# Transformer block with sliding-window and differential attention, gated merge and MLP

A Trainium2 kernel in Tile, and a series of changes to it. Each change is traced through the code, then its result is given.

The kernel normalizes 512 tokens of width 1024 with an adaptive scale and shift, then projects them with operands split into high and low F32R parts, three matmuls per product. The token statistics come from TensorE: `sums` accumulates squares in the `stat` columns of the PSUM bank `acc[6]`, and `rstd_start` reads one column per token tile. During this phase `man` keeps TensorE, VectorE, ScalarE and GpSimd in code order, and tile dependencies supply the semaphores between engines and DMAs. Later phases queue weight loads and projections in `units`, and `fill` runs them in pieces between the steps of the sliding-window and differential attention. The gated sliding-window branch is kept in `ta`, is merged with the gated differential branch, and passes through the MLP and a final normalization, with large SBUF tiles reusing slots by tag.

## The inputs

The reference program's inputs, by name, type and shape:

~~~text
x: float32 [1, 512, 1024]
c: float32 [1, 1024]
w_ada: float32 [1, 1024, 6144]
b_ada: float32 [1, 6144]
norm1_g: float32 [1, 1024]
w_in: float32 [1, 1024, 4352]
swa_sinks: float32 [1, 8]
diff_lambda: float32 [1, 4, 64]
diff_subln_g: float32 [1, 128]
w_branch_swa: float32 [1, 512, 1024]
w_branch_diff: float32 [1, 512, 1024]
w_out: float32 [1, 1024, 1024]
norm2_g: float32 [1, 1024]
w_up: float32 [1, 1024, 5632]
conv_w: float32 [1, 3, 2816]
conv_b: float32 [1, 2816]
w_down: float32 [1, 2816, 1024]
final_g: float32 [1024]
~~~

## The kernel

This version passes the check below. Parts that the changes do not touch are left out, as marked.

~~~python
from contextlib import ExitStack
import concourse.bass as bass
import concourse.tile as tile
from concourse import mybir
from concourse.masks import make_identity
from concourse._compat import with_exitstack
F32 = mybir.dt.float32
F32R = mybir.dt.float32r
AF = mybir.ActivationFunctionType
ALU = mybir.AluOpType
PSUM = bass.MemoryType.PSUM
P = 128
D = 1024
S = 512
KT = D // P
NT = S // P
DFF = 2816
FT = DFF // P
EPS = 1e-6
NEG = -1e30
LAM_INIT = 0.2
SWA_PAIRS = 4
DIFF_HEADS = 4
WB = 3
HP = 100000
ST = 6
ADA_EVERY = 7
ADA_EASY = 20
ADA_START = 16
G1_AT = 12
STAT_LAG = 10
NORM_LAG = 16
SWA_FILL = (0, 3, 6, 2, 2, 2, 2, 3)
DIFF_FILL = (3, 2, 4, 2)
NCOL = 161
TILE_QA, TILE_QD, TILE_KD, TILE_GA, TILE_GD = -2, 2, 6, 10, 18
# ... lines 37 to 56 left out
):
# ... lines 58 to 60 left out
    def pool(name, bufs=1, space=None, stack=ctx):
        kw = {} if space is None else {"space": space}
        return stack.enter_context(tc.tile_pool(name=name, bufs=bufs, reuse_waits="tile", **kw))
# ... lines 64 to 67 left out
    def bank(tag, bufs, shape, name, dt=F32):
        return ps.tile(shape, dt, tag=tag, bufs=bufs, name=name)
    def fbank(name):
        return bank("f", 2, [P, S], name)
    def sbank(name, shape=(P, S)):
        return bank("s", 3, list(shape), name)
    def tbank(name, shape=(P, S)):
        return bank("t", 2, list(shape), name)
    def vbank(name):
        return bank("v", 1, [P, S], name)
    def raw_tile(shape, name):
        return wp.tile(shape, F32, tag="raw", bufs=4, name=name)
    def split_pair(raw, shape, name):
        hi = wp.tile(shape, F32R, tag="whi", bufs=WB, name=name + "_h")
        lo = wp.tile(shape, F32R, tag="wlo", bufs=WB, name=name + "_l")
        split(hi, lo, raw)
        return hi, lo
    def split(hi, lo, src):
        nc.scalar.copy(hi, src)
        nc.vector.tensor_sub(lo, src, hi.bitcast(F32))
    def mm3(o, lh, ll, rh, rl, start, stop):
        nc.tensor.matmul(o, lh, rh, start=start, stop=False)
        nc.tensor.matmul(o, lh, rl, start=False, stop=False)
        nc.tensor.matmul(o, ll, rh, start=False, stop=stop)
    def mm3_rows(groups):
        for a, b, start, stop in ((0, 0, True, False), (0, 1, False, False), (1, 0, False, True)):
            for o, lhs, rhs in groups:
                nc.tensor.matmul(o, lhs[a], rhs[b], start=start, stop=stop)
    ident = cpool.tile([P, P], F32, name="ident")
    make_identity(nc, ident)
    ones = cpool.tile([P, P], F32, name="ones")
    nc.gpsimd.memset(ones, 1.0)
    warm = cpool.tile([P, 1], F32, name="warm")
    nc.vector.memset(warm, 0.0)
    nc.scalar.activation(warm, warm, AF.Exp)
    mhalf = cpool.tile([P, 4], F32, name="mhalf")
    nc.gpsimd.memset(mhalf, -0.5)
    cols = cpool.tile([P, NCOL], F32, name="cols")
# ... lines 106 to 109 left out
    sink = cpool.tile([P, 8], F32, name="sink")
    lamv = cpool.tile([P, 4, 64], F32, name="lamv")
    def rstd_start(ssq, n, d, wpool, plus=None):
        ms = wpool.tile([P, n], F32, tag="rs_a", bufs=3, name="ms")
        if plus is None:
            nc.vector.tensor_scalar(ms, ssq, 1.0 / d, EPS, ALU.mult, ALU.add)
        else:
            nc.vector.scalar_tensor_tensor(ms, ssq, 1.0 / d, plus, ALU.mult, ALU.add)
        r0 = wpool.tile([P, n], F32, tag="rs_c", bufs=3, name="r0")
        nc.gpsimd.tensor_tensor(r0, ms, mhalf[:, :n], ALU.pow)
        return ms, r0
    def rstd_end(dst, ms, r0, n, wpool):
        t = wpool.tile([P, n], F32, tag="rs_b", bufs=3, name="rt")
        if n == 1:
            nc.vector.scalar_tensor_tensor(t, r0, r0, ms, ALU.mult, ALU.mult)
        else:
            nc.vector.tensor_mul(t, r0, r0)
            nc.vector.tensor_mul(t, t, ms)
        nc.vector.scalar_tensor_tensor(dst, t, -3.0, r0, ALU.add, ALU.mult)
    def rstd_m2(dst, ssq, n, d, wpool, plus=None):
        rstd_end(dst, *rstd_start(ssq, n, d, wpool, plus), n, wpool)
    def parts_of(n):
        a = big.tile([P, 6, S], F32R, tag=f"h{n}A", name=f"hT{n}A")
        b = big.tile([P, 2, S], F32R, tag=f"h{n}B", name=f"hT{n}B")
        return [a[:, k] for k in range(6)] + [b[:, k] for k in range(2)]
    hTh, hTl = parts_of("h"), parts_of("l")
    p1 = ExitStack()
    pp = pool("p1", stack=p1)
    xT = big.tile([P, KT // 2, 2 * S], F32, tag="qa", name="xT")
    adaw, w0, wts = {}, {}, {}
    def load_ada(k):
        if k % 4 < 2:
            adaw[k] = big.tile([P, 2, D], F32, tag=("outh", "outl")[k % 4], name=f"adaw{k}")
        else:
            adaw[k] = pp.tile([P, 2, D], F32, tag="adaw", bufs=2, name=f"adaw{k}")
        for j in range(2):
            src = w_ada_t[(1 - j) * D + k * P : (1 - j) * D + (k + 1) * P, :] if k or j else w_ada_0
            nc.sync.dma_start(adaw[k][:, j], src)
    def load_w0(k):
        w0[k] = raw_tile([P, D], f"w0_{k}")
        nc.sync.dma_start(w0[k], w_first[k])
    def x_of(k):
        return xT[:, k // 2, k % 2 * S : k % 2 * S + S]
# ... lines 153 to 162 left out
    )
    acc = [sbank("aka"), sbank("aqa0"), sbank("aqa1"), fbank("av0"), fbank("av1"), vbank("ava"), tbank("av2"), tbank("av3")]
    FEATURES = {0: 0, 5: 1, 1: 2, 2: 3}
    TOKENS = {3: 0, 4: 1, 6: 2, 7: 3}
    man = ExitStack()
    man.enter_context(tc.manual_schedule(engines={nc.vector.engine, nc.scalar.engine, nc.tensor.engine, nc.gpsimd.engine}))
    def keep_warm(n):
        for i in range(n):
            nc.tensor.matmul(acc[5][:, :P], ones, ones, start=True, stop=True)
    keep_warm(10)
    cs = cpool.tile([P, 8], F32, name="cs")
# ... lines 174 to 177 left out
    csb = big.tile([P, D], F32, tag="row", name="csb")
    for hf in range(2):
        for k in range(4):
            nc.tensor.transpose(
                acc[hf][:, k * P : (k + 1) * P], cs[:, 4 * hf + k : 4 * hf + k + 1].to_broadcast([P, P]), ident
            )
    nc.vector.tensor_scalar_add(bsc1, bsc1, 1.0)
    nc.vector.tensor_scalar_mul(n1g, n1g, -0.5)
    nc.vector.tensor_scalar_mul(sublnc, sublnc, -0.5 * (1.0 - LAM_INIT))
    cb = cpool.tile([P, 8], F32, name="cb")
    nc.vector.tensor_mul(cb, bsc1, n1g)
    nc.vector.tensor_copy(csb[:, :S], acc[0])
    mods = {k: pp.tile([P, 16], F32, tag="mod", bufs=3, name=f"mod{k}") for k in range(KT)}
    def mod_rows(k, j):
        a = adaw[k][:, j]
        nc.vector.tensor_tensor_reduce(a, a, csb, 1.0, 0.0, ALU.mult, ALU.add, mods[k][:, 2 + j : 3 + j])
    def mod_end(k, sums):
        m = mods[k]
        nc.scalar.activation(m[:, 0:1], sums[0], AF.Identity, bias=cb[:, k : k + 1], scale=n1g[:, k : k + 1])
        nc.scalar.activation(m[:, 1:2], sums[1], AF.Identity, bias=bsh[:, k : k + 1])
    def split_hi(k):
        pl, nb = (wp, WB) if k % 2 == 0 else (pp, 2)
        wts[k] = [pl.tile([P, D], F32R, tag=g, bufs=nb, name=f"{g}0{k}") for g in ("whi", "wlo")]
        nc.scalar.copy(wts[k][0], w0[k])
    def split_lo(k):
        nc.vector.tensor_sub(wts[k][1], w0[k], wts[k][0].bitcast(F32))
    NB = 48
    def head_mod():
        for a in range(KT):
            nc.tensor.matmul(
                acc[3][:, :NB], adaw[0][:, 0, a * P : (a + 1) * P], cs[:, a : a + 1].to_broadcast([P, NB]),
                start=a == 0, stop=a == KT - 1,
            )
    stat = acc[6][:, : NT * NB].rearrange("p (t n) -> p t n", n=NB)
    zeros = pp.tile([P, NT * NB], F32, name="zeros")
    nc.gpsimd.memset(zeros, 0.0)
    keep_warm(2)
    nc.tensor.matmul(acc[6][:, : NT * NB], ones, zeros, start=True, stop=True)
    def sums(p):
        for t in range(NT):
            nc.tensor.matmul(
                stat[:, t], sqs[p][:, t * P : (t + 1) * P], ones[:, :NB], start=False, stop=True,
                skip_group_check=True,
            )
    sqs = [pp.tile([P, 2 * S], F32, tag="sq", bufs=4, name=f"sq{p}") for p in range(KT // 2)]
    for p in range(KT // 2):
        nc.scalar.activation(sqs[p], xT[:, p], AF.Square)
        if p == 1:
            nc.scalar.copy(csb[:, S:], acc[1])
        nc.vector.tensor_add(sqs[p][:, :S], sqs[p][:, :S], sqs[p][:, S:])
        sums(p)
    ms, r0 = rstd_start(stat[:, :, 0], NT, D, pp)
    head_mod()
    mod_rows(0, 1)
    rst = pp.tile([P, NT], F32, name="rst")
    rstd_end(rst, ms, r0, NT, pp)
    keep_warm(2)
    split_hi(0)
    mod_end(0, [acc[3][:, 0:1], mods[0][:, 3:4]])
    for t in range(NT):
        nc.tensor.transpose(acc[7][:, t * P : (t + 1) * P], rst[:, t : t + 1].to_broadcast([P, P]), ident)
    rstb = pp.tile([P, S], F32, name="rstb")
    hfs, tiles = {}, {}
    ALL = slice(0, S)
    def scale_x(k, sl=ALL):
        nc.vector.tensor_mul(x_of(k)[:, sl], x_of(k)[:, sl], (rstb if k else acc[7])[:, sl])
    def h_tile(k, which, sl=ALL):
        if k not in hfs:
            hfs[k] = pp.tile([P, S], F32, tag="hf", bufs=2, name=f"hf{k}")
        dst = (hTh[k], hfs[k])[which]
        tiles[k] = nc.scalar.activation(dst[:, sl], x_of(k)[:, sl], AF.Identity, bias=mods[k][:, 1:2], scale=mods[k][:, 0:1])
    def h_low(k):
        tiles[k, 0] = nc.vector.tensor_sub(hTl[k], hfs[k], hTh[k].bitcast(F32))
    def product(k, i, p):
        w, h = ((0, 0), (1, 0), (0, 1))[p]
        start, stop = k == 0 and p == 0, k == KT - 1 and p == 2
        ht = (hTh, hTl)[h][k]
        if i in FEATURES:
            c = FEATURES[i] * P
            nc.tensor.matmul(acc[i], wts[k][w][:, c : c + P], ht, start=start, stop=stop)
        else:
            t = TOKENS[i] * P
            nc.tensor.matmul(acc[i], ht[:, t : t + P], wts[k][w][:, S:], start=start, stop=stop)
    def mm_k(k, part):
        if k < KT - 1:
            for i in (3, 4, 6, 0, 1, 2, 5, 7) if k == 0 else range(8):
                product(k, i, part)
        elif part == 0:
            for i in range(8):
                product(k, i, 0)
        elif part == 1:
            for i in range(8):
                product(k, i, 1)
                product(k, i, 2)
    keep_warm(4)
    for sl in (slice(0, S // 2), slice(S // 2, S)):
        scale_x(0, sl)
        h_tile(0, 0, sl)
    h_tile(0, 1)
    nc.scalar.copy(rstb, acc[7])
    split_lo(0)
    h_low(0)
    for k in range(KT):
        n = k + 1
        mm_k(k, 0)
        if n < KT:
            split_hi(n)
            scale_x(n)
            mod_rows(n, 0)
            mod_rows(n, 1)
            mod_end(n, [mods[n][:, 2 + j : 3 + j] for j in range(2)])
            for x in range(2):
# ... lines 290 to 295 left out
    qsc = cpool.tile([P, 4], F32, name="qsc")
    for i in range(4):
        nc.gpsimd.memset(qsc[0:64, i : i + 1], 2.0 ** (i - 2))
        nc.gpsimd.memset(qsc[64:128, i : i + 1], 2.0 ** (i + 2))
    dsw = cpool.tile([P, 256], F32, name="dsw")
    nc.gpsimd.iota(dsw, [[1, 256]], base=-128, channel_multiplier=-1, allow_small_or_imprecise_dtypes=True)
    nc.gpsimd.affine_select(dsw, dsw, [[-1, 256]], ALU.is_ge, NEG, base=128, channel_multiplier=1)
    nc.gpsimd.affine_select(dsw, dsw, [[1, 256]], ALU.is_gt, NEG, base=0, channel_multiplier=-1)
    ddf = cpool.tile([P, 512], F32, name="ddf")
    nc.gpsimd.iota(ddf, [[1, 512]], base=-384, channel_multiplier=-1, allow_small_or_imprecise_dtypes=True)
    nc.gpsimd.affine_select(ddf, ddf, [[-1, 512]], ALU.is_ge, NEG, base=384, channel_multiplier=1)
    va = big.tile([P, 2, 4, 2 * P], F32R, tag="kvB", name="va")
    nc.gpsimd.memset(va.bitcast(F32), 0.0)
    man.close()
    p1.close()
    at = ExitStack()
    ap = pool("att", stack=at)
    qa = big.tile([P, 4, 2, S], F32R, tag="qa", name="qa")
    ka = big.tile([P, 2, S], F32R, tag="kvA", name="ka")
    outa = [big.tile([P, 4, S], F32R, tag=f"out{g}", name=f"outa{g}") for g in "hl"]
    def evac(hi, lo, src, scale=None):
        if scale is None:
            nc.scalar.copy(hi, src)
            nc.vector.tensor_sub(lo, src, hi.bitcast(F32))
        else:
            nc.scalar.activation(hi, src, AF.Copy, scale=scale)
            nc.vector.scalar_tensor_tensor(lo, src, scale, hi.bitcast(F32), ALU.mult, ALU.subtract)
    def evac_q(i):
        evac(qa[:, i, 0], qa[:, i, 1], acc6[i], qsc[:, i : i + 1])
    evac(ka[:, 0], ka[:, 1], acc[0])
    evac(qa[:, 0, 0], qa[:, 0, 1], acc[1], qsc[:, 0:1])
    vv = [big.tile([P, DIFF_HEADS, S], F32R, tag=f"vv{g}", name=f"vv{g}") for g in "hl"]
    vaT = big.tile([P, S], F32, tag="sq2", name="vaT")
    def keep_v(i):
        t = TOKENS[i] * P
        evac(*(v[:, :, t : t + P] for v in vv), acc[i].rearrange("p (h d) -> p h d", d=P))
    keep_v(3)
    evac(qa[:, 1, 0], qa[:, 1, 1], acc[2], qsc[:, 1:2])
    keep_v(4)
    nc.scalar.copy(vaT, acc[5])
    keep_v(6)
    keep_v(7)
    def turn_va():
        pv = tbank("pva")
        for t in range(NT):
            nc.tensor.transpose(pv[:, t * P : (t + 1) * P], vaT[:, t * P : (t + 1) * P], ident)
        pv3 = pv.rearrange("p (t d) -> p t d", t=NT)
        for a, cc in ((0, 0), (64, 192)):
            evac(va[:, 0, :, cc : cc + 64], va[:, 1, :, cc : cc + 64], pv3[:, :, a : a + 64])
    with tc.issue_after(tiles[KT - 1, 0].ins):
        nsink = cpool.tile([P, 8], F32, name="nsink")
        nc.vector.tensor_scalar_mul(nsink, sink, -1.0)
    def load_tile(n, name):
        r = raw_tile([P, KT, P], name)
        nc.sync.dma_start(r, w_tiles[n])
        return split_pair(r, [P, KT, P], name)
    man = ExitStack()
    man.enter_context(tc.manual_schedule(engines={nc.tensor.engine}))
    units, loaded, later = [], [], []
    current, tick = [], [0]
    def prefetch(most=2):
        while units and len(loaded) < most:
            load, run = units.pop(0)
            loaded.append((load(), run))
    def fill(n):
        for _ in range(n):
            if not current:
                prefetch(2 if tick[0] else 1)
                if loaded:
                    wts, run = loaded.pop(0)
                    current.append(run(wts))
                    if tick[0]:
                        prefetch()
            if tick[0] in (2, 7):
                prefetch(1 if tick[0] == 2 else 2)
            if current:
                try:
                    next(current[0])
                except StopIteration:
                    current.clear()
            for e in list(later):
                e[0] -= 1
                if e[0] <= 0:
                    later.remove(e)
                    e[1]()
            tick[0] += 1
            if tick[0] >= ADA_START and tick[0] % ADA_EVERY == 0:
                next(ada, None)
    def after(n, fn):
        later.append([n, fn])
    def steps(o, wts, rhs, nk, k0=0, cl=slice(0, P)):
        wh, wl = wts
        for k in range(nk):
# ... lines 389 to 394 left out
    def swa_scores(i, n0):
        if n0 == 0:
            c = pairs[i] = Pair()
            c.mx, c.nm, c.lsum, c.es = (
                ap.tile([P, 2, NT], F32, tag=t, bufs=2, name=f"{t}{i}") for t in ("mx", "nm", "lsum", "es")
            )
            c.sb = [ap.tile([P, 2, P], F32, tag="st0", bufs=2, name=f"st{i}_0")]
            c.sb += [ap.tile([P, 2, 256], F32, tag="st", bufs=ST, name=f"st{i}_{n}") for n in range(1, NT)]
            c.pT = []
        c = pairs[i]
        sps = [sbank(f"sw{i}_{n0}_{j}", (P, 2, 256)) for j in range(2)]
        for n in (n0, n0 + 1):
            w = P if n == 0 else 2 * P
            k0 = max(0, n - 1) * P
            qs, ks = slice(n * P, (n + 1) * P), slice(k0, k0 + w)
            mm3_rows([
                (
                    sps[j][:, n - n0, :w],
                    [qa[64 * j : 64 * j + 64, i, b, qs] for b in range(2)],
                    [ka[64 * j : 64 * j + 64, b, ks] for b in range(2)],
                )
                for j in range(2)
            ])
        for n in (n0, n0 + 1):
            w = P if n == 0 else 2 * P
            for j in range(2):
                with tc.high_priority(offset=HP):
                    c.last = nc.vector.tensor_tensor_reduce(
                        c.sb[n][:, j, :w], sps[j][:, n - n0, :w], dsw[:, 256 - w : 256], 1.0, -3e38, ALU.add, ALU.max,
                        c.mx[:, j, n : n + 1],
                    )
    def swa_softmax(i):
        with tc.high_priority(offset=HP):
            c = pairs[i]
            for j in range(2):
                h = i + 4 * j
# ... lines 431 to 443 left out
                    nc.vector.tensor_scalar_mul(c.sb[n][:, j, :w], c.sb[n][:, j, :w], c.lsum[:, j, n : n + 1])
    def swa_transpose(i, j):
        c = pairs[i]
        ph = ap.tile([P, 1024], F32R, tag="aTh", bufs=2, name=f"pTh{i}_{j}")
        pl = ap.tile([P, 1024], F32R, tag="aTl", bufs=2, name=f"pTl{i}_{j}")
        for b in range(2):
            wb = 512 if b == 0 else 384
            tp = tbank(f"tp{i}_{j}_{b}")
            for m in range(wb // P):
                kb, n = 2 * b + m // 2, 2 * b + m // 2 + m % 2
                off = (kb - max(0, n - 1)) * P
                nc.tensor.transpose(tp[:, m * P : (m + 1) * P], c.sb[n][:, j, off : off + P], ident)
            with tc.high_priority(offset=HP):
                evac(ph[:, b * 512 : b * 512 + wb], pl[:, b * 512 : b * 512 + wb], tp[:, :wb])
        c.pT.append((ph, pl))
    def swa_values(i):
        o = vbank(f"oa{i}")
        for j in range(2):
            ph, pl = pairs[i].pT[j]
            vs = slice(P * j, P * j + P)
            for kb in (0, 2, 1, 3):
                w = P if kb == 3 else 2 * P
                mm3(
                    o[:, kb * P : kb * P + w],
                    va[:, 0, kb, vs], va[:, 1, kb, vs],
                    ph[:, kb * 256 : kb * 256 + w], pl[:, kb * 256 : kb * 256 + w],
                    j == 0 and kb == 0, j == 1 and kb == 3,
                )
        evac(outa[0][:, i], outa[1][:, i], o)
    heads = {}
    def add_q(i):
        def q(wts):
            o = fbank(f"pqa{i}")
            yield from steps(o, wts, hT, KT)
            evac(qa[:, i, 0], qa[:, i, 1], o, qsc[:, i : i + 1])
        units.append((lambda: load_tile(TILE_QA + i, f"wqa{i}"), q))
    def add_head(h):
        def q(wts):
            t = heads[h] = ap.tile([P, 4, S], F32R, tag="qk", bufs=2, name=f"qk{h}")
            o = fbank(f"pq{h}")
            yield from steps(o, wts, hT, KT)
            evac(t[:, 0], t[:, 1], o, 2.0 ** (2 * h - 1))
        def k(wts):
            t = heads[h]
            o = fbank(f"pk{h}")
            yield from steps(o, wts, hT, KT)
            evac(t[:, 2], t[:, 3], o)
        for run, n in ((q, TILE_QD), (k, TILE_KD)):
            units.append((lambda n=n: load_tile(n + h, f"w{n}_{h}"), run))
    AW = 384
    def diff_scores(*ss):
# ... lines 495 to 511 left out
        for s, sps, w in ops:
            h, n = divmod(s, NT)
            mx = ap.tile([P, 2], F32, tag="dmx", bufs=3, name=f"dmx{h}_{n}")
            pm = []
            for m in range(2):
                st = ap.tile([P, w], F32, tag="st", bufs=ST, name=f"sd{h}_{n}_{m}")
# ... lines 518 to 523 left out
    def diff_softmax(s):
        with tc.high_priority(offset=HP):
# ... lines 526 to 528 left out
            lsum = ap.tile([P, 2], F32, tag="dls", bufs=3, name=f"dls{h}_{n}")
# ... lines 530 to 539 left out
    def diff_transpose(s):
        h, n = divmod(s, NT)
        if n == 0:
            aTs[h] = [ap.tile([P, 1664], F32R, tag=g, bufs=2, name=f"{g}{h}") for g in ("aTh", "aTl")]
# ... lines 544 to 549 left out
    def diff_values(h):
        aTh, aTl = aTs[h]
        o = vbank(f"od{h}")
        for k in range(NT):
            q0 = k * P
            mm3(
                o[:, q0:], vv[0][:, h, k * P : (k + 1) * P], vv[1][:, h, k * P : (k + 1) * P],
                aTh[:, k * AW + q0 : k * AW + 512], aTl[:, k * AW + q0 : k * AW + 512],
                k == 0, k == NT - 1,
            )
        sq = big.tile([P, S], F32, tag="sq2", name=f"sq{h}")
        of = big.tile([P, S], F32, tag=("kvA", "kvB")[h % 2], name=f"of{h}")
        nc.scalar.activation(sq, o, AF.Square)
        nc.scalar.activation(of, o, AF.Copy, scale=sublnc)
        def stats():
            pss = tbank(f"pss{h}", (P, NT))
            for n in range(NT):
                nc.tensor.matmul(pss[:, n : n + 1], sq[:, n * P : (n + 1) * P], ones[:, 0:1], start=True, stop=True)
            rs = ap.tile([P, NT], F32, tag="drs", bufs=2, name=f"drs{h}")
            rstd_m2(rs, pss, NT, P, ap)
            def spread():
                rb = tbank(f"rb{h}")
                for n in range(NT):
                    nc.tensor.transpose(rb[:, n * P : (n + 1) * P], rs[:, n : n + 1].to_broadcast([P, P]), ident)
                nc.vector.tensor_mul(of, of, rb)
                split(vv[0][:, h], vv[1][:, h], of)
            after(NORM_LAG, spread)
        after(STAT_LAG, stats)
    late_mod = cpool.tile([P, 32], F32, name="late_mod")
# ... lines 579 to 585 left out
    pair_w = {}
    def add_gate_a(j):
        def gate(wts):
            o = fbank(f"pga{j}")
            yield from steps(o, wts, hT, KT)
            nc.scalar.activation(ta[:, j], o, AF.Tanh, scale=0.5)
        def load():
            if j % 2 == 0:
                r = raw_tile([P, 4, 2 * P], f"wba{j}")
                for a in range(2):
                    nc.sync.dma_start(
                        r[64 * a : 64 * a + 64],
                        wba[256 * a : 256 * a + 256, j * P : (j + 2) * P].rearrange("(i p) n -> p i n", p=64),
                    )
                pair_w["a"] = split_pair(r, [P, 4, 2 * P], f"wba{j}")
            return pair_w["a"]
        def branch(wts):
            o = fbank(f"pA{j}")
            rhs = [[outa[b][:, k] for k in range(4)] for b in range(2)]
            yield from steps(o, wts, rhs, 4, cl=slice(j % 2 * P, j % 2 * P + P))
            nc.vector.scalar_tensor_tensor(ta[:, j], ta[:, j], 1.0, o, ALU.add, ALU.mult)
        units.append((lambda: load_tile(TILE_GA + j, f"wga{j}"), gate))
        units.append((load, branch))
    pairs, firsts, scored, probs, aTs = {}, {}, {}, {}, {}
    ada = ada_rows()
    add_q(2)
    add_q(3)
    add_head(0)
    add_head(1)
    with tc.issue_after(tiles[KT - 1].ins):
        prefetch(1)
        fill(SWA_FILL[0])
    swa_scores(0, 0)
    with tc.issue_after(pairs[0].last.ins):
        fill(SWA_FILL[1])
        swa_scores(0, 2)
    with tc.issue_after(pairs[0].last.ins):
        swa_softmax(0)
        lp = cpool.tile([P, 2, 64], F32, name="lp")
        ls = cpool.tile([P, 2], F32, name="ls")
        nlam = cpool.tile([P, 1], F32, name="nlam")
# ... lines 627 to 630 left out
        nc.vector.tensor_scalar_add(nlam, nlam, -LAM_INIT)
        fill(1)
        turn_va()
        fill(SWA_FILL[2] - 1)
    for i in range(SWA_PAIRS):
        more = i + 1 < SWA_PAIRS
        if more:
            swa_scores(i + 1, 0)
        fill(SWA_FILL[3])
        swa_transpose(i, 0)
        fill(SWA_FILL[4])
        swa_transpose(i, 1)
        if more:
            swa_scores(i + 1, 2)
        fill(SWA_FILL[5])
        if more:
            swa_softmax(i + 1)
        fill(SWA_FILL[6])
        swa_values(i)
        fill(SWA_FILL[7])
    while units or loaded or current:
        fill(1)
    ta = big.tile([P, KT, S], F32, tag="qa", name="ta")
    for j in range(2):
        add_gate_a(j)
    diff_scores(0, 1)
    diff_softmax(0)
    diff_softmax(1)
    fill(DIFF_FILL[0])
    for s in range(4 * DIFF_HEADS):
        h, n = divmod(s, NT)
        if n == 3 and h < 2:
            waiting = units[:]
            units.clear()
            add_head(h + 2)
            units.extend(waiting)
        if n == 0 and h:
            for j in ((2,), (3,), (4, 5))[h - 1]:
                add_gate_a(j)
        fill(DIFF_FILL[1])
        nxt = {0: (), 1: (s + 1,), 2: (s + 1,), 3: (s + 1, s + 2)}[n] if s < 15 else ()
        if nxt:
            diff_scores(*nxt)
        fill(DIFF_FILL[2])
        diff_transpose(s)
        for z in nxt:
            diff_softmax(z)
        if n == 0 and h:
            diff_values(h - 1)
            fill(DIFF_FILL[3])
    for j in range(6, KT):
        add_gate_a(j)
    fill(1)
    diff_values(DIFF_HEADS - 1)
    while units or loaded or current:
        fill(1)
    at.close()
    bp = pool("mlp")
    def gpart(i, shape, name, dt=F32):
        if i < 2:
            return big.tile(shape, dt, tag=("vvh", "vvl")[i], name=name)
        return bp.tile(shape, dt, tag=f"gT{i}", name=name)
    mg = [[bp.tile([P, 2, S], F32R, tag="gx", bufs=5, name=f"mg{i}{b}") for b in "hl"] for i in range(2)]
    mg += [[bp.tile([P, 2, S], F32R, tag="gx", bufs=5, name="mg2h"), bp.tile([P, 2, S], F32R, tag="y", name="mg2l")]]
    mg += [[bp.tile([P, 2, S], F32R, tag="fgb", name="mg3h"), gpart(5, [P, 2, S], "mg3l", F32R)]]
    mgh, mgl = ([mg[k // 2][b][:, k % 2] for k in range(KT)] for b in range(2))
    tdall = gpart(2, [P, 3, S], "tdall")
    tds = {}
    g1b = gpart(4, [P, D], "g1b")
    g1c, s2c, a2c, g2c = (late_mod[:, 8 * i : 8 * i + 8] for i in range(4))
    nc.vector.tensor_add(g1c, g1c, blate[:, 0:8])
    nc.vector.tensor_scalar_mul(g1c, g1c, 0.5)
    def spread_half(dst, src, name, hf):
        pr = tbank(f"{name}{hf}")
        for k in range(4):
            nc.tensor.transpose(pr[:, k * P : (k + 1) * P], src[:, 4 * hf + k : 4 * hf + k + 1].to_broadcast([P, P]), ident)
        nc.scalar.copy(dst[:, hf * S : (hf + 1) * S], pr)
    def spread_rows(dst, src, name):
        for hf in range(2):
            spread_half(dst, src, name, hf)
    after(G1_AT, lambda: spread_rows(g1b, g1c, "pg1"))
    def add_gate_d(j):
        def gate(wts):
            o = fbank(f"pgd{j}")
            yield from steps(o, wts, hT, KT)
            tds[j] = tdall[:, j % 3]
            nc.scalar.activation(tds[j], o, AF.Tanh, scale=0.5)
        units.append((lambda: load_tile(TILE_GD + j, f"wgd{j}"), gate))
    def add_merge(j):
        def load():
            if j % 2 == 0:
                r = raw_tile([P, 4, 2 * P], f"wbd{j}")
                nc.sync.dma_start(r, wbd[:, j * P : (j + 2) * P].rearrange("(i p) n -> p i n", p=P))
                wb = gpart(3, [P, 2, 4, 2 * P], f"wbd{j}", F32R)
                wh, wl = wb[:, 0], wb[:, 1]
                split(wh, wl, r)
                pair_w["d"] = wh, wl
            return pair_w["d"]
        def branch(wts):
            o = sbank(f"pB{j}")
            rhs = [[vv[b][:, k] for k in range(4)] for b in range(2)]
            yield from steps(o, wts, rhs, 4, cl=slice(j % 2 * P, j % 2 * P + P))
            td = tds[j]
            nc.vector.scalar_tensor_tensor(td, td, 1.0, o, ALU.add, ALU.mult)
            nc.vector.tensor_add(td, td, ta[:, j])
            split(mgh[j], mgl[j], td)
        units.append((load, branch))
    for j in range(KT):
        add_gate_d(j)
        if j:
            add_merge(j - 1)
    add_merge(KT - 1)
    while units or loaded or current or later:
        fill(1)
    for _ in ada:
        fill(1)
    while later:
        fill(1)
    man.close()
    def brow(dst, src):
        nc.gpsimd.dma_start(dst, src.partition_broadcast(P))
    TAIL = 3
    xnp = [gpart(i, [P, 2, D], f"xn{i}") for i in range(2)]
    nc.vector.tensor_add(late_mod[:, 8:], late_mod[:, 8:], blate[:, 8:])
    nc.vector.scalar_tensor_tensor(a2c, a2c, 1.0, n2g, ALU.add, ALU.mult)
    nc.vector.tensor_scalar_mul(a2c, a2c, -0.5)
    g2row = big.tile([P, D], F32, tag="row", name="g2row")
    spread_rows(g2row, g2c, "pg2")
    g2b = [g2row[:, hf * S : (hf + 1) * S] for hf in range(2)]
    x1 = big.tile([P, NT, D], F32, tag="qa", name="x1")
    for t in range(NT):
        nc.sync.dma_start(x1[:, t], xd[t * P : (t + 1) * P, :])
    def eight(name):
        return [
            [tbank(name + "0"), tbank(name + "1")],
            [fbank(name + "2"), fbank(name + "3")],
            [sbank(name + "4"), sbank(name + "5")],
            [sbank(name + "6"), vbank(name + "7")],
        ]
    def load_rows(src, k, name, gate):
        r = raw_tile([P, D], name)
        nc.sync.dma_start(r, src[k * P : (k + 1) * P, :])
        nc.vector.tensor_mul(r, r, gate)
        return split_pair(r, [P, D], name)
    def tok_proj(acc, lh, ll, wts, nk, done, half_done=None):
        def step(k, t, hfs=(0, 1)):
            wh, wl = wts[k]
            a = lh(k)[:, t * P : (t + 1) * P]
            b = ll(k)[:, t * P : (t + 1) * P]
            for hf in hfs:
                sl = slice(hf * S, (hf + 1) * S)
                nc.tensor.matmul(acc[t][hf], a, wh[:, sl], start=k == 0, stop=False)
                nc.tensor.matmul(acc[t][hf], a, wl[:, sl], start=False, stop=False)
# ... lines 784 to 796 left out
    bh = big.tile([P, 3, 4, 256], F32R, tag="hhA", name="bh")
    bl = big.tile([P, 3, 4, 256], F32R, tag="hlA", name="bl")
# ... lines 799 to 801 left out
    def add_and_stat(acc, dst, x, wpool, name):
        ss = []
        for hf in range(2):
            sl = slice(hf * S, (hf + 1) * S)
            nc.vector.tensor_add(dst[:, sl], x[:, sl], acc[hf])
            sq = wpool.tile([P, S], F32, tag="sq2", bufs=1, name=f"sq{name}{hf}")
            s1 = wpool.tile([P, 1], F32, tag="ss2", bufs=8, name=f"ss{name}{hf}")
# ... lines 809 to 812 left out
        rs = wpool.tile([P, 1], F32, tag="rs2", bufs=4, name=f"rs{name}")
        rstd_m2(rs, ss[1], 1, D, wpool, plus=ss[0])
        return rs
    NPR, H = FT // 2, S // 2
    upw = wup.rearrange("(h a p) n -> p h a n", h=2, a=4)
    def upblock(J, m, h):
        c0 = m * DFF + 2 * J * P
        return upw[:, h, :, c0 : c0 + 2 * P]
    early_w = [
        big.tile([P, 2, 4, 256], F32R, tag=g, name=f"early{i}") for i, g in enumerate(("kvA", "kvB", "outh", "outl"))
    ]
    W, R = {}, {}
    def load_raw(dst, blocks):
        nc.sync.dma_start(dst, upblock(*blocks[0]))
        for blk in blocks[1:]:
            nc.gpsimd.dma_start(dst, upblock(*blk), accum_op=ALU.add)
        return dst
    def gx4(name):
        return bp.tile([P, 4, 256], F32, tag="gx", bufs=5, name=name)
    def load_a(J, h):
        R[J, "a1%d" % (h + 1)] = load_raw(raw_tile([P, 4, 256], f"wa{J}_{h}"), [(J, 0, h)])
    def load_s1(J):
        R[J, "s1"] = load_raw(gx4(f"s1_{J}"), [(J, 1, 0), (J, 1, 1)])
    def load_s3(J):
        R[J, "s3"] = load_raw(gx4(f"s3_{J}"), [(J, 1, 0), (J, 0, 0)])
    def load_a22(J):
        R[J, "a22"] = load_raw(gx4(f"a22_{J}"), [(J, 1, 1)])
    SRC = dict(p1="a11", m5="s1", m6="s1", p2="a12", m7="s3", p3="s1", p4="a22")
    def sum_w(J, name):
        src = R[J, SRC[name]]
        nc.vector.tensor_add(src, src, R[J, "a11" if name == "m6" else "a12"])
    def cast_w(J, name):
        W[J, name] = [
            wp.tile([P, 4, 256], F32R, tag=g, bufs=WB, name=f"{name}_{J}_{g}") for g in ("whi", "wlo")
        ]
        nc.scalar.copy(W[J, name][0], R[J, SRC[name]])
    def low_w(J, name):
        hi, lo = W[J, name]
        nc.vector.tensor_sub(lo, R[J, SRC[name]], hi.bitcast(F32))
    def prep(J, name, dst=None):
        if dst is not None:
            split(dst[0], dst[1], R[J, SRC[name]])
# ... lines 855 to 870 left out
    tt = [
        big.tile([P, 2, 4, 256], F32R, tag=g, name=f"t{i + 1}") for i, g in enumerate(("kvA", "kvB", "outh", "outl"))
    ]
    b11, b21 = (big.tile([P, 4, 256], F32, tag=f"h{g}B", name=f"braw{n}") for g, n in (("h", "11"), ("l", "21")))
# ... lines 875 to 878 left out
    T = dict(
# ... lines 880 to 904 left out
    def conv_bias(J, u):
        j = 2 * J + u
        nc.scalar.activation(grow(j), av[J][:, u], AF.Identity, bias=cv[:, 66 + j : 67 + j], scale=cv[:, 44 + j : 45 + j])
    def conv_taps(J, u):
        j, a, cc = 2 * J + u, av[J][:, u], grow(2 * J + u)
        nc.vector.scalar_tensor_tensor(cc[:, 1:], a[:, : S - 1], cv[:, 22 + j : 23 + j], cc[:, 1:], ALU.mult, ALU.add)
        nc.vector.scalar_tensor_tensor(cc[:, 2:], a[:, : S - 2], cv[:, j : j + 1], cc[:, 2:], ALU.mult, ALU.add)
    def conv_gelu(J, u):
        nc.scalar.activation(grow(2 * J + u), grow(2 * J + u), AF.Gelu)
    def conv(J, u):
        conv_bias(J, u)
        conv_taps(J, u)
        conv_gelu(J, u)
    def behind(J, name):
        o = [] if name == "c22" else psum(J, name)
        g2 = g22[:, J % 2] if name in ("m5", "m7", "c22") else None
        if name == "p1":
            av[J] = big.tile([P, 2, S], F32, tag=("hhB", "hlB")[J % 2], name=f"a{J}")
# ... lines 923 to 955 left out
    def add_x(t, hf):
        sl = slice(hf * S, (hf + 1) * S)
        nc.vector.tensor_add(x1[:, t, sl], x1[:, t, sl], oacc[t][hf])
    def square2(t, hfs=(0, 1)):
        for hf in hfs:
            sq = big.tile([P, S], F32, tag="sq2", name=f"sqo{t}{hf}")
            ssq[t, hf] = bp.tile([P, 1], F32, tag="ss2", bufs=8, name=f"sso{t}{hf}")
            nc.scalar.activation(sq, x1[:, t, hf * S : (hf + 1) * S], AF.Square, accum_out=ssq[t, hf])
    def norm_a(t):
        nc.vector.tensor_scalar(ssq[t, 0], ssq[t, 0], 1.0 / D, EPS, ALU.mult, ALU.add)
        r2[t] = rstd_start(ssq[t, 1], 1, D, bp, plus=ssq[t, 0])
    def norm_b(t):
        rs = bp.tile([P, 1], F32, tag="rs2", bufs=4, name=f"rso{t}")
# ... lines 969 to 971 left out
    def norm_c(t, rs):
        nc.vector.tensor_scalar_mul(xns[t], x1[:, t], rs)
    def norm_halves(t, rs):
        nc.vector.tensor_scalar_mul(xns[t][:, :S], x1[:, t, :S], rs)
        nc.scalar.activation(xns[t][:, S:], x1[:, t, S:], AF.Copy, scale=rs)
    def turn2(t, g):
# ... lines 978 to 983 left out
        return tp
    def mod_one(dst, tp, g, kk, on_vector=False):
        k = 2 * g + kk
        if on_vector:
# ... lines 988 to 990 left out
    def ks(g):
        return slice(2 * (g % 2), 2 * (g % 2) + 2)
    def early(g, part):
# ... lines 994 to 1001 left out
        else:
            nc.vector.tensor_sub(lo, src, hi.bitcast(F32))
    def hi_t(i, src, q=slice(0, 4)):
        nc.scalar.copy(tt[i][:, 0, q], src[:, q])
    def lo_t(i, src, q=slice(0, 4)):
        nc.vector.tensor_sub(tt[i][:, 1, q], src[:, q], tt[i][:, 0, q].bitcast(F32))
    for k in range(KT - TAIL):
# ... lines 1009 to 1014 left out
    def hi_early(i):
        nc.scalar.copy(W[1, f"p{i}"][0], R[1, f"a1{i}"])
    def lo_early(i, q):
        hi, lo = W[1, f"p{i}"]
        V.tensor_sub(lo[:, q], R[1, f"a1{i}"][:, q], hi[:, q].bitcast(F32))
# ... lines 1020 to 1086 left out
    def grow(j):
        return gT[j // 4][:, j % 4]
    fgb = bp.tile([P, D], F32, tag="fgb", name="fgbr")
    pairs2 = bp.tile([P, 2 * S], F32, tag="y", name="pairs2")
# ... lines 1091 to 1238 left out
    cbuf = [big.tile([P, 2048], F32, tag=g, name=f"chain_{g}") for g in ("kvA", "kvB", "outh", "outl")]
# ... lines 1240 to 1243 left out
    s2 = big.tile([P, NPR, H], F32, tag="hhA", name="s2")
    s4 = big.tile([P, NPR, H], F32, tag="hlA", name="s4")
    second = {g: big.tile([P, 2, S], F32, tag=t, name=f"b22_{g}") for g, t in enumerate(("hhB", "hlB"))}
# ... lines 1247 to 1249 left out
    def wblock(g, a, hf):
        return wd4[:, grp[g][0] : grp[g][1], a, hf * S : (hf + 1) * S]
    def ablock(g, a, hf):
        return gT4[g][:, :, a, hf * H : (hf + 1) * H]
    def streamed(g):
        r = raw_tile([P, grp[g][1] - grp[g][0], S], f"b21_{g}")
        nc.sync.dma_start(r, wblock(g, 1, 0))
        return r
# ... lines 1258 to 1262 left out
    def thirds(g):
        return second[g]
    for g in range(len(grp)):
        nc.sync.dma_start(chain[g], wblock(g, 0, 0))
    def chained(g):
        return chain[g]
    def add_s2(g):
        nc.vector.tensor_add(s2[:, grp[g][0] : grp[g][1]], ablock(g, 0, 1), ablock(g, 0, 0))
    def add_s4(g):
        sl = slice(*grp[g])
        nc.vector.tensor_sub(s4[:, sl], s2[:, sl], ablock(g, 1, 0))
    def add_s3(g):
        nc.vector.tensor_sub(ablock(g, 0, 1), s2[:, slice(*grp[g])], ablock(g, 1, 1))
# ... lines 1276 to 1286 left out
    def square(t, hf):
        sq = big.tile([P, S], F32, tag="sq2", name=f"sqd{t}{hf}")
        s1 = bp.tile([P, 1], F32, tag="ss2", bufs=8, name=f"ssd{t}{hf}")
        nc.scalar.activation(sq, x1[:, t, hf * S : (hf + 1) * S], AF.Square, accum_out=s1)
        parts[t, hf] = s1
    def stat_start(t):
        a, b = parts[t, 0], parts[t, 1]
        nc.vector.tensor_scalar(a, a, 1.0 / D, EPS, ALU.mult, ALU.add)
        parts[t] = rstd_start(b, 1, D, bp, plus=a)
    def stat_end(t):
        rs = bp.tile([P, 1], F32, tag="rs2", bufs=4, name=f"rsd{t}")
        rstd_end(rs, *parts[t], 1, bp)
        return rs
    def res(t, hf):
        return x1[:, t, hf * S : (hf + 1) * S]
    def gate(hf):
        return g2b[hf]
    def after_pass(name):
        V = nc.vector
# ... lines 1306 to 1324 left out
                def add(u=u):
                    V.tensor_add(res(2 + u, 1), res(2 + u, 1), e2[:, u])
                    square(2 + u, 1)
                yield add
            for u in two:
                def gain(u=u):
                    V.tensor_mul(e2[:, u], res(2 + u, 1), fgb[:, S:])
                    stat_start(u)
# ... lines 1333 to 1339 left out
                def add(u=u):
                    V.tensor_add(res(u, 1), res(u, 1), e[:, u])
                    square(u, 1)
# ... lines 1343 to 1345 left out
        elif name == "p2":
# ... lines 1347 to 1349 left out
                def add(u=u):
                    V.tensor_add(res(u, 0), res(u, 0), m1[:, u])
                    square(u, 0)
                yield add
            for u in two:
                yield lambda u=u: V.tensor_mul(res(u, 0), res(u, 0), fgb[:, :S])
    def last_mul(u, sl=slice(0, S)):
        nc.vector.tensor_mul(m1[:, u, sl], dW[u][:, sl], gate(0)[:, sl])
    def last_add(u, sl=slice(0, S)):
        nc.vector.tensor_add(res(2 + u, 0)[:, sl], res(2 + u, 0)[:, sl], m1[:, u, sl])
        sq = big.tile([P, S], F32, tag="sq2", name=f"sqe{u}_{sl.start}")
        s1 = bp.tile([P, 1], F32, tag="ss2", bufs=8, name=f"sse{u}_{sl.start}")
        nc.scalar.activation(sq[:, sl], res(2 + u, 0)[:, sl], AF.Square, accum_out=s1)
        return s1
    def last_gain(u, sl=slice(0, S)):
        nc.vector.tensor_mul(m1[:, u, sl], res(2 + u, 0)[:, sl], fgb[:, sl])
    def partial(s1, plus=EPS):
        nc.vector.tensor_scalar(s1, s1, 1.0 / D, plus, ALU.mult, ALU.add)
        return s1
    def last_scale(u, rs):
        nc.vector.tensor_scalar_mul(res(2 + u, 0), m1[:, u], rs)
        nc.sync.dma_start(od[(2 + u) * P : (3 + u) * P, :S], res(2 + u, 0))
    def last_scale2(u, rs, q):
        nc.scalar.activation(res(2 + u, 1), e2[:, u], AF.Copy, scale=rs)
        q.dma_start(od[(2 + u) * P : (3 + u) * P, S:], res(2 + u, 1))
    def last_rows(todo):
# ... lines 1376 to 1396 left out
        rs0 = bp.tile([P, 1], F32, tag="rs2", bufs=4, name="rse0")
# ... lines 1398 to 1405 left out
        rs1 = bp.tile([P, 1], F32, tag="rs2", bufs=4, name="rse1")
# ... lines 1407 to 1411 left out
    def prepare(i, g):
# ... lines 1413 to 1415 left out
        wh = wp.tile([P, n, S], F32R, tag="whi", bufs=WB, name=f"{name}wh{g}")
        wl = wp.tile([P, n, S], F32R, tag="wlo", bufs=WB, name=f"{name}wl{g}")
        ax = bp.tile([P, 2, n, H], F32R, tag="gx", bufs=5, name=f"{name}a{g}")
# ... lines 1419 to 1425 left out
        ops[i, g] = ah, al, wh, wl
    def multiply(i, g, u, sl=slice(0, S)):
        name, bank2 = passes[i][:2]
        ah, al, wh, wl = ops[i, g]
# ... lines 1430 to 1439 left out
    NG = len(grp)
    HOLD = 3
    EACH = {3: (0, 2, 2, 2, 1, 1), 4: (0, 0, 1, 1, 2, 2), 5: (0, 0, 2, 2, 2, 2), 6: (0, 0, 2, 2, 2, 2)}
# ... lines 1443 to 1459 left out
_INS = [
# ... lines 1461 to 1463 left out
_OUTS = [((1, 512, 1024), "float32")]
def kernel(**inputs):
# ... lines 1466 to 1487 left out
    for name in _INS:
        a = _np.ascontiguousarray(laid[name])
        arrays[f"in_{name}_dram"] = a
        args.append(nc.dram_tensor(f"in_{name}_dram", a.shape, mybir.dt.from_np(a.dtype), kind="ExternalInput").ap())
    for i, (shape, dtype) in enumerate(_OUTS):
        dt = mybir.dt.from_np(_np.dtype(dtype))
        args.append(nc.dram_tensor(f"out_{i}_dram", shape, dt, kind="ExternalOutput").ap())
# ... lines 1495 to 1499 left out
~~~

## The check

Each version is built for the chip and then run in the instruction-level simulator with its race detector on. The run must end, and the outputs must be finite and agree with the reference within bounds. A version can fail by a data race (a PSUM bank conflict among them), a semaphore race, a deadlock, NaN or inf, wrong values, a read of memory that it has not written, or a refusal by the build. The simulator fills memory that was never written with NaN and refuses most reads of bytes that still belong to an earlier tile. Tile gives a tile its slot at its first write; tiles of one tag take their slots in the order in which the code first writes them, while other ready work may be reordered; a deadlock over slots is found when the kernel is built.

## Change 1, to the kernel above

~~~diff
--- before.py
+++ after.py
@@ -216,7 +216,7 @@
     def sums(p):
         for t in range(NT):
             nc.tensor.matmul(
-                stat[:, t], sqs[p][:, t * P : (t + 1) * P], ones[:, :NB], start=False, stop=True,
+                stat[:, t], sqs[p][:, t * P : (t + 1) * P], ones[:, :NB], start=p == 0 and t == 0, stop=True,
                 skip_group_check=True,
             )
     sqs = [pp.tile([P, 2 * S], F32, tag="sq", bufs=4, name=f"sq{p}") for p in range(KT // 2)]
~~~

The first matmul of `sums`, at `p == 0` and `t == 0`, now carries `start=True`, while the zero matmul into `acc[6]` stays. Two things are to be checked: whether the `t` = 1 to 3 columns of `stat` receive correct first sums after that start acts on their shared bank, and whether no partial sum still needed lies in `acc[6]` when that start is issued.

`stat` is 4 × 48 = 192 columns of `acc[6]`, one PSUM bank, and each matmul of `sums` has 128 stationary columns, so it writes all four 32-partition quadrants. The Trainium skill's PSUM page states that a start matmul clears has_written over its whole bank in those quadrants and overwrites its own outputs. A matmul without start overwrites where the bit is clear and adds where it is set. At `p == 0`, `t` = 0 clears the bank and writes columns 0 to 47; `t` = 1 to 3 find columns 48 to 191 clear and overwrite them with their first sums. No start follows in `sums`, so `p` = 1 to 3 add to all four groups.

The TensorE instruction just before the first `sums` is the zero matmul, which left only zeros in the 192 columns. `keep_warm` writes `acc[5]`, and the `cs` transposes write `acc[0]` and `acc[1]`. `man` keeps TensorE in code order, and matmuls complete in that order. The start therefore drops marks over zeros alone, and every sum is complete when `rstd_start` reads it.

Verdict: it passes the check.

Result: the version passed the check.

## Change 2, on top of change 1

~~~diff
--- before.py
+++ after.py
@@ -209,14 +209,11 @@
                 start=a == 0, stop=a == KT - 1,
             )
     stat = acc[6][:, : NT * NB].rearrange("p (t n) -> p t n", n=NB)
-    zeros = pp.tile([P, NT * NB], F32, name="zeros")
-    nc.gpsimd.memset(zeros, 0.0)
-    keep_warm(2)
-    nc.tensor.matmul(acc[6][:, : NT * NB], ones, zeros, start=True, stop=True)
+    keep_warm(3)
     def sums(p):
         for t in range(NT):
             nc.tensor.matmul(
-                stat[:, t], sqs[p][:, t * P : (t + 1) * P], ones[:, :NB], start=p == 0 and t == 0, stop=True,
+                stat[:, t], sqs[p][:, t * P : (t + 1) * P], ones[:, :NB], start=p == 0, stop=p == KT // 2 - 1,
                 skip_group_check=True,
             )
     sqs = [pp.tile([P, 2 * S], F32, tag="sq", bufs=4, name=f"sq{p}") for p in range(KT // 2)]
~~~

The `zeros` tile and its matmul into `acc[6]` are removed, a third `keep_warm` round is added, and each `stat[:, t]` starts at `p == 0` and stops at the last `p`. Two things are to be checked: whether each column's `p == 0` sum is still accumulated onto at `p == 1` after the other columns' starts, and whether every column `rstd_start` reads is written without the zero matmul.

Each matmul of `sums` writes 48 columns of `acc[6]` on 128 partitions, hence all four quadrants of one bank. By the Trainium skill's PSUM page, a start matmul clears has_written across the whole 2 KiB bank in those quadrants, whichever columns it writes. At `p == 0` the starts come at `t` = 0, 1, 2, 3 in turn, and each clears the marks of the ones before. Afterwards only columns 144 to 191 are marked. At `p == 1`, `t` = 0, 1 and 2 run with `start=False` on clear bits, so they overwrite their first sums; `t` = 3 adds. Rounds 2 and 3 then add to all four.

`rstd_start` reads `stat[:, :, 0]`, columns 0, 48, 96 and 144, and each was written by a start matmul, so no unwritten data is read.

The lost `sqs[0]` holds the squares of `x_of(0)` and `x_of(1)`, 256 of the 1024 features. For tokens 0 to 383 the sum covers 768 features yet is divided by `D`, so `rst` is too large in magnitude. `scale_x` carries this into `hTh` and `hTl`, and the outputs are finite but wrong.

Verdict: it gives wrong values.

Result: the version gave wrong values.

~~~text
output 0 (1, 512, 1024): relative error 4.769e-01 (under 2e-2 is asked for); farthest at (0, 303, 326): 94.09748840332031 for -104.02577209472656
~~~

## Change 3, to the kernel above

This one passes the check and is taken as given; a later change starts from it.

~~~diff
--- before.py
+++ after.py
@@ -142,7 +142,7 @@
             adaw[k] = big.tile([P, 2, D], F32, tag=("outh", "outl")[k % 4], name=f"adaw{k}")
         else:
             adaw[k] = pp.tile([P, 2, D], F32, tag="adaw", bufs=2, name=f"adaw{k}")
-        for j in range(2):
+        for j in (1, 0):
             src = w_ada_t[(1 - j) * D + k * P : (1 - j) * D + (k + 1) * P, :] if k or j else w_ada_0
             nc.sync.dma_start(adaw[k][:, j], src)
     def load_w0(k):
~~~

## Change 4, on top of change 3

~~~diff
--- before.py
+++ after.py
@@ -201,7 +201,7 @@
         nc.scalar.copy(wts[k][0], w0[k])
     def split_lo(k):
         nc.vector.tensor_sub(wts[k][1], w0[k], wts[k][0].bitcast(F32))
-    NB = 48
+    NB = P
     def head_mod():
         for a in range(KT):
             nc.tensor.matmul(
@@ -209,14 +209,11 @@
                 start=a == 0, stop=a == KT - 1,
             )
     stat = acc[6][:, : NT * NB].rearrange("p (t n) -> p t n", n=NB)
-    zeros = pp.tile([P, NT * NB], F32, name="zeros")
-    nc.gpsimd.memset(zeros, 0.0)
     keep_warm(2)
-    nc.tensor.matmul(acc[6][:, : NT * NB], ones, zeros, start=True, stop=True)
     def sums(p):
         for t in range(NT):
             nc.tensor.matmul(
-                stat[:, t], sqs[p][:, t * P : (t + 1) * P], ones[:, :NB], start=False, stop=True,
+                stat[:, t], sqs[p][:, t * P : (t + 1) * P], ones[:, :NB], start=p == 0, stop=p == KT // 2 - 1,
                 skip_group_check=True,
             )
     sqs = [pp.tile([P, 2 * S], F32, tag="sq", bufs=4, name=f"sq{p}") for p in range(KT // 2)]
@@ -226,12 +223,11 @@
             nc.scalar.copy(csb[:, S:], acc[1])
         nc.vector.tensor_add(sqs[p][:, :S], sqs[p][:, :S], sqs[p][:, S:])
         sums(p)
+    mod_rows(0, 1)
     ms, r0 = rstd_start(stat[:, :, 0], NT, D, pp)
     head_mod()
-    mod_rows(0, 1)
     rst = pp.tile([P, NT], F32, name="rst")
     rstd_end(rst, ms, r0, NT, pp)
-    keep_warm(2)
     split_hi(0)
     mod_end(0, [acc[3][:, 0:1], mods[0][:, 3:4]])
     for t in range(NT):
@@ -304,8 +300,7 @@
     ddf = cpool.tile([P, 512], F32, name="ddf")
     nc.gpsimd.iota(ddf, [[1, 512]], base=-384, channel_multiplier=-1, allow_small_or_imprecise_dtypes=True)
     nc.gpsimd.affine_select(ddf, ddf, [[-1, 512]], ALU.is_ge, NEG, base=384, channel_multiplier=1)
-    va = big.tile([P, 2, 4, 2 * P], F32R, tag="kvB", name="va")
-    nc.gpsimd.memset(va.bitcast(F32), 0.0)
+    va = big.tile([P, NT, P], F32, tag="kvB", name="va")
     man.close()
     p1.close()
     at = ExitStack()
@@ -339,9 +334,7 @@
         pv = tbank("pva")
         for t in range(NT):
             nc.tensor.transpose(pv[:, t * P : (t + 1) * P], vaT[:, t * P : (t + 1) * P], ident)
-        pv3 = pv.rearrange("p (t d) -> p t d", t=NT)
-        for a, cc in ((0, 0), (64, 192)):
-            evac(va[:, 0, :, cc : cc + 64], va[:, 1, :, cc : cc + 64], pv3[:, :, a : a + 64])
+        nc.scalar.copy(va.rearrange("p t d -> p (t d)"), pv)
     with tc.issue_after(tiles[KT - 1, 0].ins):
         nsink = cpool.tile([P, 8], F32, name="nsink")
         nc.vector.tensor_scalar_mul(nsink, sink, -1.0)
@@ -444,8 +437,7 @@
                     nc.vector.tensor_scalar_mul(c.sb[n][:, j, :w], c.sb[n][:, j, :w], c.lsum[:, j, n : n + 1])
     def swa_transpose(i, j):
         c = pairs[i]
-        ph = ap.tile([P, 1024], F32R, tag="aTh", bufs=2, name=f"pTh{i}_{j}")
-        pl = ap.tile([P, 1024], F32R, tag="aTl", bufs=2, name=f"pTl{i}_{j}")
+        pt = ap.tile([P, 1024], F32, tag=("aTh", "aTl")[j], bufs=2, name=f"pT{i}_{j}")
         for b in range(2):
             wb = 512 if b == 0 else 384
             tp = tbank(f"tp{i}_{j}_{b}")
@@ -454,20 +446,17 @@
                 off = (kb - max(0, n - 1)) * P
                 nc.tensor.transpose(tp[:, m * P : (m + 1) * P], c.sb[n][:, j, off : off + P], ident)
             with tc.high_priority(offset=HP):
-                evac(ph[:, b * 512 : b * 512 + wb], pl[:, b * 512 : b * 512 + wb], tp[:, :wb])
-        c.pT.append((ph, pl))
+                nc.scalar.copy(pt[:, b * 512 : b * 512 + wb], tp[:, :wb])
+        c.pT.append(pt)
     def swa_values(i):
         o = vbank(f"oa{i}")
-        for j in range(2):
-            ph, pl = pairs[i].pT[j]
-            vs = slice(P * j, P * j + P)
-            for kb in (0, 2, 1, 3):
-                w = P if kb == 3 else 2 * P
-                mm3(
-                    o[:, kb * P : kb * P + w],
-                    va[:, 0, kb, vs], va[:, 1, kb, vs],
-                    ph[:, kb * 256 : kb * 256 + w], pl[:, kb * 256 : kb * 256 + w],
-                    j == 0 and kb == 0, j == 1 and kb == 3,
+        for kb in (0, 2, 1, 3):
+            w = P if kb == 3 else 2 * P
+            for j in range(2):
+                hd = slice(64 * j, 64 * j + 64)
+                nc.tensor.matmul(
+                    o[hd, kb * P : kb * P + w], va[:, kb, hd], pairs[i].pT[j][:, kb * 256 : kb * 256 + w],
+                    start=kb == 0, stop=kb == 3, skip_group_check=True,
                 )
         evac(outa[0][:, i], outa[1][:, i], o)
     heads = {}
@@ -680,7 +669,7 @@
             fill(DIFF_FILL[3])
     for j in range(6, KT):
         add_gate_a(j)
-    fill(1)
+    fill(4)
     diff_values(DIFF_HEADS - 1)
     while units or loaded or current:
         fill(1)
~~~

`NB` becomes `P`, start flags replace the `stat` zero matmul, the sliding-window value product becomes unsplit F32 matmuls per 64-partition half, and `mod_rows(0, 1)`, `keep_warm` and `fill` calls change. Two things are to be checked: whether each `stat[:, t]` keeps its `p == 0` sum through the other columns' starts in `acc[6]`, and whether both halves of `o` in `swa_values` accumulate every `kb` correctly.

With `NB = P`, `stat` spans 4 × 128 = 512 columns, the whole bank of `acc[6]`, and each matmul of `sums` writes all four quadrants. The Trainium skill's PSUM page has a start matmul clear has_written for the full bank in its quadrants. The starts at `p == 0` follow one another for `t` = 0 to 3, each clearing its predecessors' marks, so only columns 384 to 511 end up marked. At `p == 1`, `t` = 0, 1 and 2 meet clear bits and overwrite their first sums; `t` = 3 adds.

In `swa_values`, `hd` covers 64 partitions: quadrants 0 and 1 for `j` = 0, 2 and 3 for `j` = 1. Their `kb == 0` starts do not touch each other. Blocks 0, 2, 1, 3 write columns 0–255, 256–511, 128–383 and 384–511, so the first two overwrite and the last two add. This place holds.

`rstd_start` thus reads, for tokens 0 to 383, sums lacking 256 of 1024 features. `rst` is too large in magnitude, `scale_x` spreads the error, and the outputs are finite but wrong.

Verdict: it gives wrong values.

Result: the version gave wrong values.

~~~text
output 0 (1, 512, 1024): relative error 4.769e-01 (under 2e-2 is asked for); farthest at (0, 303, 326): 94.09750366210938 for -104.02649688720703
~~~

## Change 5, to the kernel above

~~~diff
--- before.py
+++ after.py
@@ -24,13 +24,12 @@
 WB = 3
 HP = 100000
 ST = 6
-ADA_EVERY = 7
+ADA_EVERY = 8
 ADA_EASY = 20
-ADA_START = 16
-G1_AT = 12
+ADA_START = 4
 STAT_LAG = 10
 NORM_LAG = 16
-SWA_FILL = (0, 3, 6, 2, 2, 2, 2, 3)
+SWA_FILL = (2, 2, 5, 2, 2, 2, 2, 3)
 DIFF_FILL = (3, 2, 4, 2)
 NCOL = 161
 TILE_QA, TILE_QD, TILE_KD, TILE_GA, TILE_GD = -2, 2, 6, 10, 18
@@ -209,14 +208,11 @@
                 start=a == 0, stop=a == KT - 1,
             )
     stat = acc[6][:, : NT * NB].rearrange("p (t n) -> p t n", n=NB)
-    zeros = pp.tile([P, NT * NB], F32, name="zeros")
-    nc.gpsimd.memset(zeros, 0.0)
-    keep_warm(2)
-    nc.tensor.matmul(acc[6][:, : NT * NB], ones, zeros, start=True, stop=True)
+    keep_warm(3)
     def sums(p):
         for t in range(NT):
             nc.tensor.matmul(
-                stat[:, t], sqs[p][:, t * P : (t + 1) * P], ones[:, :NB], start=False, stop=True,
+                stat[:, t], sqs[p][:, t * P : (t + 1) * P], ones[:, :NB], start=p == 0, stop=p == KT // 2 - 1,
                 skip_group_check=True,
             )
     sqs = [pp.tile([P, 2 * S], F32, tag="sq", bufs=4, name=f"sq{p}") for p in range(KT // 2)]
@@ -260,7 +256,7 @@
             nc.tensor.matmul(acc[i], ht[:, t : t + P], wts[k][w][:, S:], start=start, stop=stop)
     def mm_k(k, part):
         if k < KT - 1:
-            for i in (3, 4, 6, 0, 1, 2, 5, 7) if k == 0 else range(8):
+            for i in (3, 4, 6, 7, 0, 1, 2, 5) if k == 0 else range(8):
                 product(k, i, part)
         elif part == 0:
             for i in range(8):
@@ -613,7 +609,6 @@
     add_head(0)
     add_head(1)
     with tc.issue_after(tiles[KT - 1].ins):
-        prefetch(1)
         fill(SWA_FILL[0])
     swa_scores(0, 0)
     with tc.issue_after(pairs[0].last.ins):
@@ -659,14 +654,11 @@
     fill(DIFF_FILL[0])
     for s in range(4 * DIFF_HEADS):
         h, n = divmod(s, NT)
-        if n == 3 and h < 2:
-            waiting = units[:]
-            units.clear()
-            add_head(h + 2)
-            units.extend(waiting)
-        if n == 0 and h:
-            for j in ((2,), (3,), (4, 5))[h - 1]:
-                add_gate_a(j)
+        if n == 0 and 0 < h < 3:
+            add_head(h + 1)
+        elif s == 12:
+            add_gate_a(2)
+            add_gate_a(3)
         fill(DIFF_FILL[1])
         nxt = {0: (), 1: (s + 1,), 2: (s + 1,), 3: (s + 1, s + 2)}[n] if s < 15 else ()
         if nxt:
@@ -696,19 +688,6 @@
     mgh, mgl = ([mg[k // 2][b][:, k % 2] for k in range(KT)] for b in range(2))
     tdall = gpart(2, [P, 3, S], "tdall")
     tds = {}
-    g1b = gpart(4, [P, D], "g1b")
-    g1c, s2c, a2c, g2c = (late_mod[:, 8 * i : 8 * i + 8] for i in range(4))
-    nc.vector.tensor_add(g1c, g1c, blate[:, 0:8])
-    nc.vector.tensor_scalar_mul(g1c, g1c, 0.5)
-    def spread_half(dst, src, name, hf):
-        pr = tbank(f"{name}{hf}")
-        for k in range(4):
-            nc.tensor.transpose(pr[:, k * P : (k + 1) * P], src[:, 4 * hf + k : 4 * hf + k + 1].to_broadcast([P, P]), ident)
-        nc.scalar.copy(dst[:, hf * S : (hf + 1) * S], pr)
-    def spread_rows(dst, src, name):
-        for hf in range(2):
-            spread_half(dst, src, name, hf)
-    after(G1_AT, lambda: spread_rows(g1b, g1c, "pg1"))
     def add_gate_d(j):
         def gate(wts):
             o = fbank(f"pgd{j}")
@@ -751,9 +730,19 @@
         nc.gpsimd.dma_start(dst, src.partition_broadcast(P))
     TAIL = 3
     xnp = [gpart(i, [P, 2, D], f"xn{i}") for i in range(2)]
-    nc.vector.tensor_add(late_mod[:, 8:], late_mod[:, 8:], blate[:, 8:])
+    g1b = gpart(4, [P, D], "g1b")
+    nc.vector.tensor_add(late_mod, late_mod, blate)
+    g1c, s2c, a2c, g2c = (late_mod[:, 8 * i : 8 * i + 8] for i in range(4))
+    nc.vector.tensor_scalar_mul(g1c, g1c, 0.5)
     nc.vector.scalar_tensor_tensor(a2c, a2c, 1.0, n2g, ALU.add, ALU.mult)
     nc.vector.tensor_scalar_mul(a2c, a2c, -0.5)
+    def spread_rows(dst, src, name):
+        for hf in range(2):
+            pr = tbank(f"{name}{hf}")
+            for k in range(4):
+                nc.tensor.transpose(pr[:, k * P : (k + 1) * P], src[:, 4 * hf + k : 4 * hf + k + 1].to_broadcast([P, P]), ident)
+            nc.scalar.copy(dst[:, hf * S : (hf + 1) * S], pr)
+    spread_rows(g1b, g1c, "pg1")
     g2row = big.tile([P, D], F32, tag="row", name="g2row")
     spread_rows(g2row, g2c, "pg2")
     g2b = [g2row[:, hf * S : (hf + 1) * S] for hf in range(2)]
~~~

The zero matmul yields to per-column start flags in `sums`, fill and ada constants change, head and gate units are queued at other steps, and `g1b` is built after the merge. Two things are to be checked: whether each `stat[:, t]` keeps its `p == 0` sum through the other columns' starts, and whether every `ta[:, j]` the merge reads is written by a queued `add_gate_a(j)`.

The four `sums` matmuls at `p == 0` each start in the one bank of `acc[6]`, 48 columns apiece. A start clears has_written over the whole bank, so only columns 144 to 191 stay marked, and at `p == 1` the matmuls for `t` = 0, 1 and 2 overwrite their first sums. This fault is silent: the sums stay finite, and only the comparison after the run exposes it.

`ta` is `[P, KT, S]` F32 under tag `"qa"`, 16 KiB per partition, in the slot that `qa` filled. `add_gate_a(j)` writes `ta[:, j]`. Its calls pass `j` = 0 and 1 from `for j in range(2)`, 2 and 3 at `s == 12`, and 6 and 7 from `for j in range(6, KT)`. The deleted tuple `(4, 5)` has no successor, so `ta[:, 4]` and `ta[:, 5]` still hold `qa[:, 2, 0]` and `qa[:, 2, 1]`.

`add_merge` is queued for all eight `j`. For `j` = 4, `nc.vector.tensor_add(td, td, ta[:, j])` reads 2 KiB per partition that belong to `qa`. The simulator refuses it mid-run, before outputs are compared; a chip would add stale queries.

Verdict: it reads memory that it has not written, or goes out of bounds.

Result: the version read memory that it had not written, or went out of bounds.

~~~text
RuntimeError: Attempt to read data for sbuf tensor ta_1334 (id: 168) accessed memory that's potentially conflicting with
  - qa_572 (line 309, id: 82)
~~~
